# A change to a kernel

A Trainium2 kernel in Tile for eight cores. Each change is traced through the code before it is run; then its result is given, and at the end why.

## The inputs

From the reference program:

~~~python
D_MODEL = 1024
BATCH = 1
SEQ = 256
DEPTH = 1
RET_HEADS = 8
RET_QK_DIM = 64
RET_V_DIM = 128
RET_CHUNK = 128
ROPE_BASE = 10000.0
MOBA_HEADS = 8
MOBA_HEAD_DIM = 64
MOBA_BLOCK = 256
MOBA_TOPK = 3
MOBA_Q_CHUNK = 32
REL_BUCKETS = 32
REL_MAX_DIST = 2048
PEER_HEADS = 8
PEER_N_KEYS = 128
PEER_N_EXPERTS = PEER_N_KEYS * PEER_N_KEYS
PEER_QUERY_DIM = 256
PEER_TOPK = 16
PEER_TOKEN_CHUNK = 128
NORM_EPS = 1e-6
NEG_INF = -1e30
RET_QK_W = RET_HEADS * RET_QK_DIM
RET_V_W = RET_HEADS * RET_V_DIM
MOBA_W = MOBA_HEADS * MOBA_HEAD_DIM
IN_SIZES = (RET_QK_W, RET_QK_W, RET_V_W, RET_V_W, MOBA_W, MOBA_W, MOBA_W, D_MODEL, D_MODEL)
IN_WIDTH = sum(IN_SIZES)
kernel_name = "hybrid_retention_moba_peer_layer"
_drawn_inputs = setup_float32
def setup_float32(seed: int = 0) -> dict:
    key = jax.random.key(0)
    ks = jax.random.split(key, 14)
    f32 = jnp.float32
    nrm = lambda k, shape, scale: jax.random.normal(k, shape, f32) * scale
    return {
        "x": nrm(ks[0], (BATCH, SEQ, D_MODEL), 1.0),
        "mix_norm_g": 1.0 + nrm(ks[1], (DEPTH, D_MODEL), 0.1),
        "w_in": nrm(ks[2], (DEPTH, D_MODEL, IN_WIDTH), D_MODEL ** -0.5),
        "ret_w_branch": nrm(ks[3], (DEPTH, RET_V_W, D_MODEL), RET_V_W ** -0.5),
        "moba_q_gain": 1.0 + nrm(ks[4], (DEPTH, MOBA_HEAD_DIM), 0.1),
        "moba_k_gain": 1.0 + nrm(ks[5], (DEPTH, MOBA_HEAD_DIM), 0.1),
        "moba_w_branch": nrm(ks[6], (DEPTH, MOBA_W, D_MODEL), MOBA_W ** -0.5),
        "rel_bias": nrm(ks[7], (REL_BUCKETS, MOBA_HEADS), 0.5),
        "w_out": nrm(ks[8], (DEPTH, D_MODEL, D_MODEL), D_MODEL ** -0.5),
        "ffn_norm_g": 1.0 + nrm(ks[9], (DEPTH, D_MODEL), 0.1),
        "peer_w_q": nrm(ks[10], (DEPTH, D_MODEL, PEER_HEADS * PEER_QUERY_DIM), D_MODEL ** -0.5),
        "peer_sub_keys": nrm(ks[11], (DEPTH, PEER_HEADS, 2, PEER_N_KEYS, PEER_QUERY_DIM // 2), (PEER_QUERY_DIM // 2) ** -0.5),
        "peer_u": nrm(ks[12], (DEPTH, PEER_N_EXPERTS, D_MODEL), D_MODEL ** -0.5),
        "peer_v": nrm(ks[13], (DEPTH, PEER_N_EXPERTS, D_MODEL), D_MODEL ** -0.5),
    }
def setup_float32(seed=0):
    import zlib
    import numpy as np
    out = dict(_drawn_inputs(seed))
    spreads = {}
    factors = {'moba_q_gain': 6.11,
     'moba_k_gain': 5.314,
     'ffn_norm_g': 8.0,
     'peer_w_q': 3.923,
     'peer_sub_keys': 3.931,
     'peer_u': 4.33,
     'peer_v': 3.913}
    for name, (base, spread) in spreads.items():
        noise = np.random.default_rng([zlib.crc32(name.encode()), seed]).standard_normal(out[name].shape)
        drawn = base * np.exp(spread * noise) if base else spread * noise
        out[name] = __import__('jax').numpy.asarray(drawn.astype(out[name].dtype))
    for name, factor in factors.items():
        out[name] = (out[name] * factor).astype(out[name].dtype)
    return out
def setup_inputs():
    return {k: jnp.asarray(v).astype(jnp.bfloat16) for k, v in setup_float32(0).items()}
~~~

## The kernel

This version passes the check below.

~~~python
import math
import numpy as np
import ml_dtypes
import concourse.bass as bass
import concourse.tile as tile
from concourse import mybir
DT = mybir.dt
BF, F16, F32, U32, I32 = DT.bfloat16, DT.float16, DT.float32, DT.uint32, DT.int32
AF = mybir.ActivationFunctionType
OP = mybir.AluOpType
AX = mybir.AxisListType
ALL = ("core_a", "core_b", "hbm")
GROUPS = [list(range(8))]
EPS = 1e-6
NEG = -1e30
def input_shard_spec():
    return {
        "ret_w_branch": (None, None, ALL),
        "moba_w_branch": (None, None, ALL),
        "rel_bias": (None, ALL),
        "w_out": (None, None, ALL),
        "peer_w_q": (None, None, ALL),
        "peer_sub_keys": (None, ALL, None, None, None),
        "peer_u": (None, ALL, None),
        "peer_v": (None, ALL, None),
    }
def _tables():
    bf = ml_dtypes.bfloat16
    half = 32
    inv = np.float32(10000.0) ** (-np.arange(half, dtype=np.float32) / np.float32(half))
    ang = np.arange(256, dtype=np.float32)[:, None] * inv[None, :].astype(np.float32)
    c, s = np.cos(ang), np.sin(ang)
    rope = np.stack([np.concatenate([c, c], 1), np.concatenate([-s, s], 1)], 1)
    rope = rope.reshape(2, 128, 2, 64).transpose(1, 0, 2, 3)
    lg = np.log1p(-np.exp2(-5.0 - np.arange(8, dtype=np.float64)))
    rel = np.arange(256)[None, :] - np.arange(256)[:, None]
    dec = np.where(rel >= 0, np.exp(np.maximum(rel, 0)[None] * lg[:, None, None]), 0.0)
    dec = np.concatenate([dec[:, :128, :], dec[:, 128:, 128:]], 2) / 8
    n = np.arange(256)
    nf = np.maximum(n, 1).astype(np.float32)
    large = 16 + (np.log(nf / np.float32(16)) / np.float32(math.log(2048 / 16)) * np.float32(16)).astype(np.int32)
    bucket = np.where(n < 16, n, np.minimum(large, 31))
    oh = np.zeros((33, 384), np.float32)
    for m in range(384):
        if m <= 255:
            oh[bucket[255 - m], m] = 1
        else:
            oh[32, m] = 1
    eye = np.eye(128, dtype=np.float32)
    return dict(
        rope=np.ascontiguousarray(rope.astype(np.float16)),
        dec=dec.astype(np.float16),
        oh=oh.astype(bf),
        eye32=eye,
        eyes=np.stack([eye, eye[::-1]], 1).astype(bf),
        esel=np.concatenate([np.concatenate([np.zeros((128, 128 * c)), eye, np.zeros((128, 896 - 128 * c))], 1) for c in range(8)], 1).astype(bf),
        io16=np.tile(np.arange(128, dtype=np.float32), (128, 1)).astype(np.float16),
        iof=np.tile(np.arange(16, dtype=np.float32), (128, 1)),
    )
def kernel(tc, ins, outs):
    nc = tc.nc
    out = outs[0]
    tab = {k: nc.inline_tensor(v, name="tab_" + k) for k, v in _tables().items()}
    pid = nc.partition_id()
    ET = mybir.EngineType
    with (
        tc.sbuf_pool(name="big", bufs=1) as big,
        tc.sbuf_pool(name="wk", bufs=2) as wk,
        tc.sbuf_pool(name="ub", bufs=4) as ub,
        tc.psum_pool(name="tp", bufs=2) as tp,
        tc.psum_pool(name="mm", bufs=4) as mm,
        tc.psum_pool(name="pa", bufs=2) as pa,
        tc.tile_pool(name="dr", bufs=1, space=bass.MemoryType.DRAM) as dr,
        tc.manual_schedule(engines={ET.PE, ET.DVE, ET.Activation, ET.SP}),
    ):
        v, a, g, pe = nc.vector, nc.scalar, nc.gpsimd, nc.tensor
        def B(name, shape, dtype, tag=None):
            return big.tile(shape, dtype, name=name, tag=tag or name)
        def MM(name, shape=(128, 512), dtype=F32):
            return mm.tile(list(shape), dtype, name=name, tag="mm")
        def TP(name, shape, dtype):
            return tp.tile(list(shape), dtype, name=name, tag="tp")
        wz = B("wz", [128, 128], BF)
        v.memset(wz[:], 0.0)
        def warm(n):
            pwz = pa.tile([128, 512], F32, name="pwz", tag="pa")
            for _ in range(n):
                pe.matmul(pwz[:, 0:128], wz[:], wz[:], start=True, stop=True)
        warm(24)
        wrm = B("wrm", [128, 2], F32)
        v.memset(wrm[:], 0.0)
        a.activation(wrm[:, 1:2], wrm[:, 0:1], AF.Exp)
        x_sb = B("x_sb", [128, 2, 1024], BF)
        xv = ins["x"][0].rearrange("(a p) d -> p a d", p=128)
        eyes = B("eyes", [128, 2, 128], BF)
        oh = B("oh", [33, 384], BF)
        grow = B("grow", [11, 128], BF)
        v.memset(grow[:], 0.0)
        rb = B("rb", [33, 1], BF)
        v.memset(rb[32:33, :], NEG)
        nc.sync.dma_start(x_sb[:, 0, :], xv[:, 0, :])
        a.dma_start(eyes[:], tab["eyes"][:])
        a.dma_start(grow[0:8, :], ins["mix_norm_g"][0].rearrange("(k p) -> k p", p=128))
        nc.sync.dma_start(x_sb[:, 1, :], xv[:, 1, :])
        g.dma_start(rb[0:32, :], ins["rel_bias"][:])
        a.dma_start(oh[:], tab["oh"][:])
        g.dma_start(grow[8:9, :], ins["ffn_norm_g"][:, bass.ds(pid * 128, 128)])
        g.dma_start(grow[9:10, 0:64], ins["moba_q_gain"][:])
        g.dma_start(grow[10:11, 0:64], ins["moba_k_gain"][:])
        w_in = ins["w_in"][0].rearrange("(k p) n -> p k n", p=128)
        w_sb = B("w_sb", [128, 8, 832], BF, "t16")
        segs = [(3072, 64, 0), (3584, 64, 64), (0, 64, 128), (512, 64, 192), (4096, 64, 256),
                (1024, 128, 320), (2048, 128, 448), (4608, 128, 576), (5632, 128, 704)]
        def load_w(lo, hi):
            for src, wd, dst in segs[lo:hi]:
                nc.sync.dma_start(w_sb[:, :, dst:dst + wd], w_in[:, :, bass.ds(pid * wd + src, wd)])
        load_w(0, 2)
        w16 = B("w16", [1, 384], BF)
        wdram = dr.tile([1, 384], BF, name="wdram")
        hank = B("hank", [128, 256], BF)
        eye32 = B("eye32", [128, 128], F32)
        rope = B("rope", [128, 2, 2, 64], F16)
        dec = B("dec", [128, 384], F16)
        xo = B("xo", [128, 2, 128], BF)
        wr = B("wr", [128, 8, 128], BF)
        wm = B("wm", [128, 4, 128], BF)
        keys = B("keys", [128, 2, 128], BF)
        wq = B("wq", [128, 8, 256], BF)
        wo = B("wo", [128, 8, 128], BF)
        iof = B("iof", [128, 16], F32)
        io16 = B("io16", [128, 128], F16)
        iot = B("iot", [128, 128, 16], F16)
        u_in = ins["peer_u"][0].rearrange("(j p) d -> p j d", p=128)
        u_sb = {}
        v_sb = B("v_sb", [128, 16, 1024], BF)
        v_in = ins["peer_v"][0].rearrange("(j p) d -> p j d", p=128)
        gscr = dr.tile([1, 64], F16, name="gscr")
        ngate = [0]
        def gate(ap):
            n = ngate[0]
            ngate[0] += 1
            nc.sync.dma_start(gscr[0:1, 2 * n:2 * n + 2], ap)
        QCH = (0, 1, 2, 6, 7)
        u_q = ins["peer_u"][0].rearrange("(c e j) (q x) -> c q j e x", c=8, j=32, q=4)
        def load_u(c):
            ut = ub.tile([128, 2, 1024], BF, name="u_sb")
            if c in QCH:
                for q in range(4):
                    nc.sync.dma_start(ut[q * 32:(q + 1) * 32].rearrange("p t (e x) -> p (t e) x", e=4), u_q[c, q])
            else:
                nc.sync.dma_start(ut[:], u_in[:, 2 * c:2 * c + 2, :])
            u_sb[c] = ut
        ident, anti = eyes[:, 0, :], eyes[:, 1, :]
        id16 = B("id16", [128, 128], F16)
        g.tensor_copy(id16[:], ident)
        ones32 = B("ones32", [128, 128], F32)
        g.memset(ones32[:], 1.0)
        ones16 = B("ones16", [128, 128], F16)
        g.memset(ones16[:], 1.0)
        onesb = B("onesb", [128, 1], BF)
        g.memset(onesb[:], 1.0)
        nhalf = B("nhalf", [128, 4], F32)
        g.memset(nhalf[:], -0.5)
        def prsqrt(ap, add):
            v.tensor_scalar(ap, ap, add, None, OP.add)
            g.tensor_tensor(ap, ap, nhalf[:, 0:2], OP.pow)
        ss = B("ss", [128, 2], F32)
        rstd = B("rstd", [128, 2], F32)
        rsh = B("rsh", [128, 2], F32)
        e2 = B("e2", [128, 2], F32)
        def xsq(t):
            junk = wk.tile([128, 1024], BF, name="junk", bufs=1)
            a.activation(junk[:], x_sb[:, t, :], AF.Square, scale=1.0 / 32, accum_out=ss[:, t:t + 1])
        xsq(0)
        xsq(1)
        g.tensor_scalar(rstd[:], ss[:], EPS, None, OP.add)
        g.tensor_tensor(rstd[:], rstd[:], nhalf[:, 0:2], OP.pow)
        xgs = [B("xg%d" % t, [128, 8, 128], F32, "xg%d" % t) for t in range(2)]
        xh = B("xh", [128, 8, 256], F16, "t4a")
        xl = B("xl", [128, 8, 256], F16, "t4b")
        pts = []
        pg = MM("pg", (128, 16), BF)
        gT = B("gT", [128, 16], F32)
        gT2 = B("gT2", [128, 16], F32)
        pe.transpose(pg[:, 0:8], grow[0:8, :], ident[0:8, 0:8])
        v.tensor_copy(gT[:, 0:8], pg[:, 0:8])
        for t in range(2):
            pt = TP("pt", [128, 8, 128], BF)
            for k in range(8):
                pe.transpose(pt[:, k, :], x_sb[:, t, k * 128:(k + 1) * 128], ident)
            pts.append(pt)
        pw = MM("pw")
        pe.matmul(pw[0:1, 0:384], rb[:], oh[:], start=True, stop=True)
        warm(10)
        for t in range(2):
            v.tensor_tensor(xgs[t][:], pts[t][:], gT[:, 0:8, None].to_broadcast([128, 8, 128]), OP.mult)
            a.copy(xh[:, :, t * 128:(t + 1) * 128], xgs[t][:])
        a.copy(w16[:], pw[0:1, 0:384])
        nc.sync.dma_start(eye32[:], tab["eye32"][:])
        load_w(2, 4)
        nc.sync.dma_start(rope[:], tab["rope"][:])
        load_w(4, 6)
        nc.sync.dma_start(wdram[:], w16[:])
        nc.sync.dma_start(dec[:], tab["dec"][bass.ds(pid, 1)].rearrange("a p n -> p (a n)"))
        load_w(6, 7)
        hs_ = wdram[:]
        nc.sync.dma_start(hank[:], bass.AP(tensor=hs_.tensor, offset=hs_.offset, ap=[[1, 128], [1, 256]]))
        load_w(7, 9)
        nc.sync.dma_start(xo[:], xv[:, :, bass.ds(pid * 128, 128)])
        nc.sync.dma_start(wr[:], ins["ret_w_branch"][0].rearrange("(p k) n -> p k n", k=8))
        nc.sync.dma_start(wm[:], ins["moba_w_branch"][0].rearrange("(p k) n -> p k n", k=4))
        nc.sync.dma_start(keys[:], ins["peer_sub_keys"][0, 0].rearrange("c n d -> n c d"))
        nc.sync.dma_start(wq[:], ins["peer_w_q"][0].rearrange("(k p) n -> p k n", p=128))
        nc.sync.dma_start(wo[:], ins["w_out"][0].rearrange("(p k) n -> p k n", k=8))
        nc.sync.dma_start(io16[:], tab["io16"][:])
        nc.sync.dma_start(iof[:], tab["iof"][:])
        v.tensor_tensor(xl[:, :, 0:128], xgs[0][:], xh[:, :, 0:128], OP.subtract)
        v.tensor_scalar(e2[:], ss[:], EPS, EPS, OP.add, OP.mult)
        v.tensor_scalar(rsh[:], rstd[:], 0.5, None, OP.mult)
        v.tensor_tensor(xl[:, :, 128:256], xgs[1][:], xh[:, :, 128:256], OP.subtract)
        ts_ = [slice(t * 128, (t + 1) * 128) for t in range(2)]
        vv = B("vv", [128, 2, 192], F16)
        qkn = B("qkn", [128, 2, 128], F32)
        hq = [B("hq%d" % t, [128, 2], F32) for t in range(2)]
        rqk = B("rqk", [128, 2, 128], F16)
        psA = [MM("psA%d" % t) for t in range(2)]
        psBq = MM("psBq", (128, 2, 128))
        psBv = MM("psBv", (128, 2, 192))
        psBg = pa.tile([128, 2, 128], F32, name="psBg", tag="pa")
        def amm(t, src, start):
            for k in range(8):
                pe.matmul(psA[t][:, 0:128], src[:, k, ts_[t]], w_sb[:, k, 0:128], start=(start and k == 0), stop=(not start and k == 7))
        def bmm(ps, t, lo, hi):
            for k in range(8):
                pe.matmul(ps[:, t, :], xh[:, k, ts_[t]], w_sb[:, k, lo:hi], start=(k == 0), stop=(k == 7))
        diag = B("diag", [128, 2, 128], F32)
        gk = B("gk", [64, 1], F32)
        amm(0, xh, True)
        bmm(psBq, 0, 128, 256)
        a.activation(rqk[:, 0, :], psBq[:, 0, :], AF.Copy, scale=rstd[:, 0:1])
        amm(1, xh, True)
        pg2 = TP("pg2", (128, 16), BF)
        pe.transpose(pg2[:, 0:11], grow[:], ident[0:11, 0:11])
        v.tensor_copy(gT2[:, 0:11], pg2[:, 0:11])
        v.scalar_tensor_tensor(gk[:], gT2[0:64, 9:10], 0.125, gT2[0:64, 10:11], OP.mult, OP.mult)
        amm(0, xl, False)
        bmm(psBq, 1, 128, 256)
        def sqs(t):
            junk2 = wk.tile([128, 2, 64], F32, name="junk2")
            for c in range(2):
                a.activation(junk2[:, c, :], psA[t][:, c * 64:(c + 1) * 64], AF.Square, scale=0.125, accum_out=hq[t][:, c:c + 1])
        def hqp(t):
            v.tensor_scalar(hq[t][:], hq[t][:], e2[:, t:t + 1], None, OP.add)
            g.tensor_tensor(hq[t][:], hq[t][:], nhalf[:, 0:2], OP.pow)
        def qnorm(t):
            v.tensor_tensor(qkn[:, t, :].rearrange("p (c d) -> p c d", c=2),
                            psA[t][:, 0:128].rearrange("p (c d) -> p c d", c=2),
                            hq[t][:, :, None].to_broadcast([128, 2, 64]), OP.mult)
        m1 = B("m1", [128, 2, 2, 64], F32)
        m2 = B("m2", [128, 2, 2, 64], F32)
        rqk16 = B("rqk16", [128, 2, 2, 64], F16)
        def rotary(t, part):
            r3 = rqk[:, t, :].rearrange("p (c d) -> p c d", c=2)
            if part:
                v.tensor_tensor(rqk16[:, t], m1[:, t], m2[:, t], OP.add)
                return
            v.tensor_tensor(m1[:, t], r3, rope[:, t, 0:1, :].to_broadcast([128, 2, 64]), OP.mult)
            for h in range(2):
                o_, i_ = slice(h * 32, h * 32 + 32), slice(32 - h * 32, 64 - h * 32)
                v.tensor_tensor(m2[:, t, :, o_], r3[:, :, i_], rope[:, t, 1:2, o_].to_broadcast([128, 2, 32]), OP.mult)
        rotary(0, 0)
        sqs(0)
        a.activation(rqk[:, 1, :], psBq[:, 1, :], AF.Copy, scale=rstd[:, 1:2])
        amm(1, xl, False)
        rotary(0, 1)
        hqp(0)
        sqs(1)
        qT = B("qT", [64, 256], F32)
        kT = B("kT", [64, 256], F32)
        rT = B("rT", [64, 2, 256], F16)
        prt = TP("prt", [128, 2, 256], F16)
        pq = [TP("pqk0", [128, 256], F32), MM("pqk1", (128, 256))]
        def qkT(t, part):
            if part == 0:
                for c in range(2):
                    pe.transpose(pq[c][0:64, ts_[t]], qkn[:, t, c * 64:(c + 1) * 64], eye32[:])
                a.copy(qT[:, ts_[t]], pq[0][0:64, ts_[t]])
            else:
                v.tensor_scalar(kT[:, ts_[t]], pq[1][0:64, ts_[t]], gk[:], None, OP.mult)
        def rtT(t):
            for c in range(2):
                pe.transpose(prt[0:64, c, ts_[t]], rqk16[:, t, c, :], id16[:])
            a.copy(rT[:, :, ts_[t]], prt[0:64, :, ts_[t]])
        rtT(0)
        bmm(psBv, 0, 256, 448)
        rotary(1, 0)
        hqp(1)
        qnorm(0)
        rotary(1, 1)
        warm(4)
        a.activation(vv[:, 0, :], psBv[:, 0, :], AF.Copy, scale=rstd[:, 0:1])
        qkT(0, 0)
        rtT(1)
        bmm(psBv, 1, 256, 448)
        qnorm(1)
        qkT(0, 1)
        qkT(1, 0)
        qkT(1, 1)
        psr = pa.tile([128, 512], F32, name="psr", tag="pa")
        rs16 = B("rs16", [128, 384], F16)
        pe.matmul(psr[:, 0:256], rT[:, 1, 0:128], rT[:, 0, :], start=True, stop=True)
        pe.matmul(psr[:, 256:384], rT[:, 1, 128:256], rT[:, 0, 128:256], start=True, stop=True)
        a.activation(vv[:, 1, :], psBv[:, 1, :], AF.Copy, scale=rstd[:, 1:2])
        psS = [MM("psS%d" % t) for t in range(2)]
        def logits(t):
            n = 128 * (t + 1)
            pe.matmul(psS[t][:, 0:n], qT[:, t * 128:(t + 1) * 128], kT[:, 0:n], start=True, stop=False)
            pe.matmul(psS[t][:, 0:n], anti, hank[:, 256 - n:256], start=False, stop=True)
        nms = [wk.tile([128, 1], F32, name="nm") for _ in range(2)]
        zs = [wk.tile([128, 1], F32, name="z") for _ in range(2)]
        p32s = [wk.tile([128, 256], F32, name="p32") for _ in range(2)]
        p16s = [wk.tile([128, 256], F16, name="p16") for _ in range(2)]
        def smax(t):
            v.tensor_reduce(nms[t][:], psS[t][:, 0:128 * (t + 1)], AX.X, OP.max, negate=True)
        def sexp(t):
            n = 128 * (t + 1)
            a.activation(p32s[t][:, 0:n], psS[t][:, 0:n], AF.Exp, bias=nms[t][:], accum_out=zs[t][:])
        def snorm(t):
            n = 128 * (t + 1)
            v.reciprocal(zs[t][:], zs[t][:])
            v.tensor_scalar(p16s[t][:, 0:n], p32s[t][:, 0:n], zs[t][:], None, OP.mult)
        logits(0)
        v.tensor_tensor(rs16[:], psr[:, 0:384], dec[:], OP.mult)
        smax(0)
        sexp(0)
        logits(1)
        smax(1)
        sexp(1)
        pso = psr[:, 0:256].rearrange("p (t c) -> p t c", t=2)
        pe.matmul(pso[:, 0, :], rs16[:, 0:128], vv[:, 0, 64:192], start=True, stop=True)
        pe.matmul(pso[:, 1, :], rs16[:, 128:256], vv[:, 0, 64:192], start=True, stop=False)
        pe.matmul(pso[:, 1, :], rs16[:, 256:384], vv[:, 1, 64:192], start=False, stop=True)
        bmm(psBg, 0, 448, 576)
        bmm(psBg, 1, 448, 576)
        psG = [MM("psG%d" % c) for c in range(2)]
        def gates(c):
            for k in range(8):
                pe.matmul(psG[c][:, 0:256], w_sb[:, k, 576 + c * 128:704 + c * 128], xh[:, k, :], start=(k == 0), stop=(k == 7))
        gates(0)
        mvar = B("mvar", [128, 2, 2], F32)
        for t in range(2):
            st = wk.tile([128, 6], F32, name="st")
            v.bn_stats(st[:], pso[:, t, :])
            v.bn_aggr(mvar[:, t, :], st[:])
        prsqrt(mvar[:, :, 1], EPS)
        snorm(0)
        snorm(1)
        th = B("th", [128, 2, 128], F32)
        s1 = B("s1", [128, 2, 128], F32)
        for t in range(2):
            a.activation(th[:, t, :], psBg[:, t, :], AF.Tanh, scale=rsh[:, t:t + 1])
        for t in range(2):
            a.activation(diag[:, t, :], eye32[:], AF.Copy, scale=rstd[:, t:t + 1])
        pT = B("pT", [128, 3, 128], F16)
        ptp = TP("ptp", [128, 3, 128], F16)
        for t in range(2):
            for j in range(t + 1):
                pe.transpose(ptp[:, t + j, :], p16s[t][:, j * 128:(j + 1) * 128], id16[:])
        for t in range(2):
            v.scalar_tensor_tensor(s1[:, t, :], th[:, t, :], 1.0, psBg[:, t, :], OP.add, OP.mult)
        v.tensor_copy(pT[:], ptp[:])
        po = MM("po")
        pe.matmul(po[0:64, 0:128], vv[:, 0, 0:64], pT[:, 0, :], start=True, stop=True)
        pe.matmul(po[0:64, 128:256], vv[:, 0, 0:64], pT[:, 1, :], start=True, stop=False)
        pe.matmul(po[0:64, 128:256], vv[:, 1, 0:64], pT[:, 2, :], start=False, stop=True)
        atT = B("atT", [64, 256], F16)
        a.copy(atT[:], po[0:64, 0:256])
        grT = B("grT", [128, 256], F16)
        pgr = TP("pgr", [128, 2, 128], F16)
        gr = B("gr", [128, 2, 128], F16)
        on = B("on", [128, 2, 128], F32)
        for t in range(2):
            v.scalar_tensor_tensor(on[:, t, :], pso[:, t, :], mvar[:, t, 0:1], s1[:, t, :], OP.subtract, OP.mult)
        for t in range(2):
            v.tensor_scalar(gr[:, t, :], on[:, t, :], mvar[:, t, 1:2], rsh[:, t:t + 1], OP.mult, OP.mult)
            pe.transpose(pgr[:, t, :], gr[:, t, :], id16[:])
        v.tensor_copy(grT[:], pgr[:].rearrange("p a b -> p (a b)"))
        gate(grT[0:1, 0:2])
        load_u(0)
        load_u(1)
        prb = TP("prb", [128, 256], F32)
        for t in range(2):
            pe.matmul(prb[:, t * 128:(t + 1) * 128], ones32[:], diag[:, t, :], start=True, stop=True)
        rbc = B("rbc", [128, 256], F32)
        a.copy(rbc[:], prb[:])
        gates(1)
        gath_r = B("gath_r", [128, 8, 256], F16, "t4c")
        gath_a = B("gath_a", [128, 4, 256], F16, "t4d")
        with tc.collective(replica_groups=GROUPS, shared_outs=[gath_a[:], gath_r[:]], sems=2, stream="e1") as cc:
            cc.remote_dma_broadcast_einops(gath_a[:], atT[:], remote_sem=cc.sems[0], repeat="R (m k) f -> S (R m) k f", sizes=dict(k=4))
            cc.remote_dma_broadcast_einops(gath_r[:], grT[:], remote_sem=cc.sems[1], repeat="R (m k) f -> S (R m) k f", sizes=dict(k=8))
            cc.wait_inc(cc.sems[0], 16, acquire=[gath_a[:]])
            cc.wait_inc(cc.sems[1], 16, acquire=[gath_r[:]])
        tg = B("tg", [128, 2, 256], F32)
        for c in range(2):
            v.tensor_tensor(tg[:, c, :], psG[c][:, 0:256], rbc[:], OP.mult)
            a.activation(tg[:, c, :], tg[:, c, :], AF.Tanh, scale=0.5)
        xoT = B("xoT", [128, 256], F32)
        xog = B("xog", [128, 256], F32)
        gho = B("gho", [128, 1], F32)
        pxo = TP("pxo", [128, 256], BF)
        for t in range(2):
            pe.transpose(pxo[:, t * 128:(t + 1) * 128], xo[:, t, :], ident)
        a.copy(xoT[:], pxo[:])
        a.activation(xog[:], pxo[:], AF.Copy, scale=gT2[:, 8:9])
        a.activation(wrm[:, 1:2], wrm[:, 0:1], AF.Gelu)
        v.tensor_scalar(gho[:], gT2[:, 8:9], 0.5, None, OP.mult)
        uT = B("uT", [128, 4, 2048], F32)
        uTb = uT[:].bitcast(BF).rearrange("p q (e s) -> p q s e", s=2)
        def utrans(j, eng):
            ptu = TP("ptu", [128, 4, 128], F32)
            for q in range(4):
                pe.transpose(ptu[:, q, :], u_sb[j // 2][:, j % 2, :].bitcast(F32).rearrange("p (m y) -> p y m", y=4)[:, q], eye32[:])
            (v.tensor_copy if eng is v else a.copy)(uT[:, :, j * 128:(j + 1) * 128], ptu[:])
        def utq(j):
            v.transpose(uT[:, :, j * 128:(j + 1) * 128].rearrange("p b (e j) -> p e b j", e=4),
                        u_sb[j // 2][:, j % 2, :].bitcast(F32).rearrange("p (e i b) -> p e b i", e=4, b=4))
        keysT = B("keysT", [128, 2, 128], BF)
        wqT = B("wqT", [128, 2, 1024], BF)
        wqk = B("wqk", [128, 8, 256], F16)
        ptk = TP("ptk", [128, 2, 128], BF)
        for c in range(2):
            pe.transpose(ptk[:, c, :], keys[:, c, :], ident)
        v.tensor_copy(keysT[:], ptk[:])
        psz = MM("psz")
        psy = [MM("psy%d" % t, (128, 128)) for t in range(2)]
        for r in range(4):
            pe.matmul(psz[:, 0:256], wm[:, r, :], gath_a[:, r, :], start=(r == 0), stop=(r == 3))
        for t in range(2):
            for r in range(8):
                pe.matmul(psy[t][:], wr[:, r, :], gath_r[:, r, ts_[t]], start=(r == 0), stop=(r == 7))
        mb_ = B("mb_", [128, 256], F32)
        ma_ = B("ma_", [128, 256], F32)
        m16 = B("m16", [128, 256], F16)
        v.scalar_tensor_tensor(mb_[:], tg[:, 1, :], 1.0, psz[:, 0:256], OP.add, OP.mult)
        for t in range(2):
            v.scalar_tensor_tensor(ma_[:, ts_[t]], tg[:, 0, ts_[t]], 1.0, psy[t][:], OP.add, OP.mult)
            v.tensor_tensor(m16[:, ts_[t]], ma_[:, ts_[t]], mb_[:, ts_[t]], OP.add)
        gath_m = B("gath_m", [128, 8, 256], F16, "t4a")
        with tc.collective(replica_groups=GROUPS, shared_outs=[gath_m[:]], sems=1, stream="e2") as cc:
            cc.remote_dma_broadcast_einops(gath_m[:], m16[:], remote_sem=cc.sems[0], repeat="R (m k) f -> S (R m) k f", sizes=dict(k=8))
            cc.wait_inc(cc.sems[0], 16, acquire=[gath_m[:]])
        gate(m16[0:1, 0:2])
        load_u(2)
        def wqkp(k2):
            ps = MM("pwk", (128, 2, 256))
            for kk in range(2):
                for c in range(2):
                    k = k2 * 2 + kk
                    pe.matmul(ps[:, kk, c * 128:(c + 1) * 128], wqT[:, c, :].rearrange("p (m x) -> p x m", x=8)[:, k], keysT[:, c, :],
                              start=True, stop=True)
            a.copy(wqk[:, k2 * 2:k2 * 2 + 2, :], ps[:])
        for c in range(2):
            ptq = TP("ptq", [128, 8, 128], BF)
            for k in range(8):
                pe.transpose(ptq[:, k, :], wq[:, k, c * 128:(c + 1) * 128], ident)
            (v.tensor_copy if c else a.copy)(wqT[:, c, :], ptq[:].rearrange("p k d -> p (k d)"))
        wqkp(0)
        wqkp(1)
        for j in range(0, 4):
            utq(j)
        warm(12)
        px = [MM("px%d" % t, (128, 128)) for t in range(2)]
        for t in range(2):
            for r in range(8):
                pe.matmul(px[t][:], wo[:, r, :], gath_m[:, r, ts_[t]], start=(r == 0), stop=(r == 7))
        warm(16)
        x2 = B("x2", [128, 256], F32)
        x2h = B("x2h", [128, 256], F16)
        sq = B("sq", [128, 256], BF)
        pay = B("pay", [128, 256], F16)
        pss_ = B("pss_", [128, 2], F32)
        for t in range(2):
            v.scalar_tensor_tensor(pay[:, ts_[t]], px[t][:], gho[:], xog[:, ts_[t]], OP.mult, OP.add)
        for t in range(2):
            v.scalar_tensor_tensor(x2[:, ts_[t]], px[t][:], 0.5, xoT[:, ts_[t]], OP.mult, OP.add)
        a.activation(sq[:], x2[:], AF.Square, scale=1.0 / 32)
        pss2 = MM("pss2", (128, 2))
        for t in range(2):
            pe.matmul(pss2[:, t:t + 1], sq[:, t * 128:(t + 1) * 128], onesb[:], start=True, stop=True)
        v.tensor_scalar(pss_[:], pss2[:], EPS / 8, None, OP.add)
        gx = B("gx", [128, 8, 256], F16, "t4b")
        gxf = gx[:]
        gss = B("gss", [128, 8, 2], F32)
        with tc.collective(replica_groups=GROUPS, shared_outs=[gx[:], gss[:]], sems=2, stream="e2b") as cc:
            cc.remote_dma_broadcast_einops(gx[:], pay[:], remote_sem=cc.sems[0], repeat="R (k x) f -> S (R k) x f", sizes=dict(x=8))
            cc.remote_dma_broadcast_einops(gss[:], pss_[:], remote_sem=cc.sems[1], repeat="R p f -> S p R f")
            cc.wait_inc(cc.sems[0], 16, acquire=[gx[:]])
            cc.wait_inc(cc.sems[1], 16, acquire=[gss[:]])
        wqkp(2)
        wqkp(3)
        gate(pss_[0:1, 0:1].bitcast(F16))
        for c in range(3, 8):
            load_u(c)
        esel = B("esel", [128, 1024], BF)
        nc.sync.dma_start(esel[:], tab["esel"][:, bass.ds(pid * 1024, 1024)])
        a.copy(x2h[:], x2[:])
        for j in range(4, 6):
            utq(j)
        warm(6)
        r2 = B("r2", [128, 2], F32)
        v.tensor_reduce(r2[:], gss[:].rearrange("p r t -> p t r"), AX.X, OP.add)
        g.tensor_tensor(r2[:], r2[:], nhalf[:, 0:2], OP.pow)
        psc = [pa.tile([128, 512], F32, name="psc%d" % t, tag="pa") for t in range(2)]
        def scores(t):
            for k in range(8):
                pe.matmul(psc[t][:, 0:256], gxf[:, k, t * 128:(t + 1) * 128], wqk[:, k, :], start=(k == 0), stop=(k == 7))
        scores(0)
        diag2 = B("diag2", [128, 2, 128], F16, "diag")
        for t in range(2):
            v.tensor_scalar(diag2[:, t, :], id16[:], r2[:, t:t + 1], None, OP.mult)
        prb2 = TP("prb2", [128, 256], F32)
        for t in range(2):
            pe.matmul(prb2[:, t * 128:(t + 1) * 128], ones16[:], diag2[:, t, :], start=True, stop=True)
        r2bc = B("r2bc", [128, 256], F16)
        a.copy(r2bc[:], prb2[:])
        h2 = B("h2", [128, 8, 256], F16, "t4c")
        scores(1)
        utrans(6, a)
        idxT = [B("idxT%d" % t, [16, 8, 3, 16], F16) for t in range(2)]
        idx = [B("idx%d" % t, [128, 3, 16], F16) for t in range(2)]
        tk = [dict() for _ in range(2)]
        def topk_a(t):
            ps = psc[t]
            top = wk.tile([128, 2, 16], F32, name="top")
            tix = wk.tile([128, 2, 16], U32, name="tix")
            tif = wk.tile([128, 2, 16], F32, name="tif")
            srs = [wk.tile([128, 128], F32, name="sr%d" % c) for c in range(2)]
            sc = [ps[:, c * 128:(c + 1) * 128] for c in range(2)]
            for c in range(2):
                v.max(top[:, c, 0:8], sc[c])
            if t == 0:
                for k in range(0, 8, 2):
                    v.tensor_tensor(h2[:, k:k + 2, :], gxf[:, k:k + 2, :], r2bc[:, None, :].to_broadcast([128, 2, 256]), OP.mult)
            for c in range(2):
                v.match_replace(srs[c][:], top[:, c, 0:8], sc[c], -3e38)
            for c in range(2):
                v.max(top[:, c, 8:16], srs[c][:])
            cand = wk.tile([128, 112], F32, name="cand")
            v.tensor_tensor(cand[:, 0:64].rearrange("p (a b) -> p a b", b=16), top[:, 0, 0:4, None].to_broadcast([128, 4, 16]),
                            top[:, 1, None, :].to_broadcast([128, 4, 16]), OP.add)
            v.tensor_tensor(cand[:, 64:112].rearrange("p (a b) -> p a b", b=4), top[:, 0, 4:16, None].to_broadcast([128, 12, 4]),
                            top[:, 1, None, 0:4].to_broadcast([128, 12, 4]), OP.add)
            for c in range(2):
                v.max_index(tix[:, c, 0:8], top[:, c, 0:8], sc[c])
                v.max_index(tix[:, c, 8:16], top[:, c, 8:16], srs[c][:])
            v.tensor_copy(tif[:], tix[:])
            tk[t].update(tif=tif, cand=cand)
        def topk_m(t):
            cand = tk[t]["cand"]
            cf = cand[:]
            cr = wk.tile([128, 112], F32, name="cr")
            fin = wk.tile([128, 16], F32, name="fin")
            pos = wk.tile([128, 16], U32, name="pos")
            dlt = wk.tile([128, 16], F32, name="dlt")
            th2 = wk.tile([128, 16], F32, name="th2")
            rsc = wk.tile([128, 1], F32, name="rsc")
            v.max(fin[:, 0:8], cf)
            v.tensor_scalar(rsc[:], r2[:, t:t + 1], 0.5, None, OP.mult)
            v.match_replace(cr[:], fin[:, 0:8], cf, -3e38)
            v.max_index(pos[:, 0:8], fin[:, 0:8], cf)
            v.max(fin[:, 8:16], cr[:])
            v.tensor_scalar(dlt[:], fin[:], fin[:, 0:1], None, OP.subtract)
            v.max_index(pos[:, 8:16], fin[:, 8:16], cr[:])
            tk[t].update(pos=pos, th2=th2, dlt=dlt, rsc=rsc)
        def topk_b(t):
            tif, pos, th2 = (tk[t][n] for n in ("tif", "pos", "th2"))
            pk = wk.tile([128, 3, 16], F32, name="pk")
            ab = wk.tile([128, 2, 16], U32, name="ab")
            abf = wk.tile([128, 2, 16], F32, name="abf")
            z = wk.tile([128, 1], F32, name="z2")
            ex = wk.tile([128, 16], F32, name="ex")
            eq = [wk.tile([128, 16, 16], F32, name="eq") for _ in range(2)]
            v.tensor_scalar(ab[:, 0, :], pos[:], 4, None, OP.logical_shift_right)
            v.tensor_scalar(ab[:, 1, :], pos[:], 2, None, OP.logical_shift_right)
            v.tensor_scalar(ex[:], th2[:], -1.0, 1.0, OP.mult, OP.add)
            v.scalar_tensor_tensor(abf[:, 0, :], ab[:, 1, :], -12.0, ab[:, 0, :], OP.add, OP.max)
            v.reciprocal(ex[:], ex[:])
            v.tensor_scalar(abf[:, 1, :], abf[:, 0, :], -4.0, -48.0, OP.mult, OP.add)
            v.scalar_tensor_tensor(abf[:, 1, :], abf[:, 0, :], -16.0, abf[:, 1, :], OP.mult, OP.max)
            v.tensor_tensor(abf[:, 1, :], abf[:, 1, :], pos[:], OP.add)
            for c in range(2):
                v.tensor_tensor(eq[c][:], abf[:, c, :, None].to_broadcast([128, 16, 16]),
                                iof[:, None, :].to_broadcast([128, 16, 16]), OP.is_equal)
            v.scalar_tensor_tensor(ex[:], th2[:], 1.0, ex[:], OP.add, OP.mult, accum_out=z[:])
            for c in range(2):
                v.tensor_tensor(eq[c][:], eq[c][:], tif[:, c, None, :].to_broadcast([128, 16, 16]), OP.mult)
            v.reciprocal(z[:], z[:])
            v.tensor_reduce(pk[:, 0, :], eq[0][:], AX.X, OP.add)
            v.tensor_scalar(pk[:, 2, :], ex[:], z[:], None, OP.mult)
            v.tensor_reduce(pk[:, 1, :], eq[1][:], AX.X, OP.add)
            tk[t]["pk"] = pk
        def topk_t(t):
            a.activation(tk[t]["th2"][:], tk[t]["dlt"][:], AF.Tanh, scale=tk[t]["rsc"][:])
        def topk_c(t):
            pti = TP("pti", (128, 512), F32)
            for q in range(3):
                pe.transpose(pti[0:16, q * 128:(q + 1) * 128], tk[t]["pk"][:, q, :], eye32[:])
            a.copy(idxT[t][:].rearrange("k s q t -> k q s t"),
                   pti[0:16, 0:384].rearrange("k (q s t) -> k q s t", q=3, s=8))
            with tc.collective(replica_groups=GROUPS, shared_outs=[idx[t][:].rearrange("p q t -> p (q t)")], sems=1, stream="e3%d" % t) as cc:
                cc.remote_dma_broadcast_einops(idx[t][:].rearrange("p q t -> p (q t)"), idxT[t][:].rearrange("k s q t -> k (s q t)"),
                                               remote_sem=cc.sems[0], rearrange="R k (S f) -> S (R k) f")
                cc.wait_inc(cc.sems[0], 16, acquire=[idx[t][:].rearrange("p q t -> p (q t)")])
        AT = B("AT", [128, 16, 256], F16, "t16")
        def uphase(j0, j1):
            for j in range(j0, j1):
                ps = MM("psu")
                for k in range(8):
                    pe.matmul(ps[:, 0:256], uTb[:, k // 2, k % 2, j * 128:(j + 1) * 128], h2[:, k, :], start=(k == 0), stop=(k == 7))
                a.activation(AT[:, j, :], ps[:, 0:256], AF.Gelu)
        P1 = [B("P1%d" % t, [128, 128, 16], F16, "xg%d" % t) for t in range(2)]
        P2 = [B("P2%d" % t, [128, 128, 16], F16, ("x_sb", "wqT")[t]) for t in range(2)]
        gs = [B("gs%d" % t, [128, 8, 16, 16], F16, ("t4d", "t4a")[t]) for t in range(2)]
        grx = [B("grx%d" % t, [128, 8, 16, 16], F16, ("wq", "grx1")[t]) for t in range(2)]
        HT = [B("HT%d" % t, [128, 16, 128], F16, ("t4b", "t4d")[t]) for t in range(2)]
        def onehot(t, q):
            sl = slice(q * 8, q * 8 + 8)
            ib = [idx[t][:, n, None, sl].to_broadcast([128, 128, 8]) for n in range(3)]
            v.tensor_tensor(P1[t][:, :, sl], iot[:, :, sl], ib[0], OP.is_equal)
            v.tensor_tensor(P2[t][:, :, sl], iot[:, :, sl], ib[1], OP.is_equal)
            v.tensor_tensor(P1[t][:, :, sl], P1[t][:, :, sl], ib[2], OP.mult)
        def gphase(t, q):
            gv = gs[t][:].rearrange("p c j t -> p t (c j)")
            ps = MM("psg", (128, 4, 128))
            for i in range(4):
                pe.matmul(ps[:, i, :], P2[t][:, :, q * 4 + i], P1[t][:, :, q * 4 + i], start=True, stop=True)
            a.copy(gv[:, q * 4:q * 4 + 4, :], ps[:])
        def exch4(t):
            o_, i_ = [q[t][:].rearrange("p c j t -> p c (j t)") for q in (grx, gs)]
            with tc.collective(replica_groups=GROUPS, shared_outs=[o_], sems=1, stream="e4%d" % t) as cc:
                cc.remote_dma_broadcast_einops(o_, i_, remote_sem=cc.sems[0], rearrange="R p S f -> S p R f")
                cc.wait_inc(cc.sems[0], 16, acquire=[o_])
        def hphase(t, j0=0, j1=16):
            for j in range(j0, j1, 4):
                v.tensor_tensor(HT[t][:, j:j + 4, :].rearrange("p j (r t) -> p j r t", r=8),
                                AT[:, j:j + 4, t * 128:(t + 1) * 128].rearrange("p j (r t) -> p j r t", r=8),
                                grx[t][:, :, j:j + 4, :].rearrange("p r j t -> p j r t"), OP.mult)
        accs = {}
        pieces = {(t, h): (h * 512, 512, 0) for t in range(2) for h in range(2)}
        pieces[1, 1] = (512, 448, 0)
        pieces[1, 2] = (960, 64, 1)
        def vmm(t, h, j0, j1):
            lo, w, _ = pieces[t, h]
            if j0 == 0:
                accs[t, h] = pa.tile([128, 512], F32, name="ac", tag="pa")
                pe.matmul(accs[t, h][:, 0:w], x2h[:, t * 128:(t + 1) * 128], esel[:, lo:lo + w], start=True, stop=False)
            for j in range(j0, j1):
                pe.matmul(accs[t, h][:, 0:w], HT[t][:, j, :], v_sb[:, j, lo:lo + w], start=False, stop=(j == 15))
        def vout(t, h):
            lo, w, direct = pieces[t, h]
            part = wk.tile([128, 512], BF, name="part")
            a.copy(part[:, 0:w], accs[t, h][:, 0:w])
            if direct:
                ri = B("rid", [128, 8, w], BF, "wr")[:]
            else:
                ri = wk.tile([128, 512], BF, name="ri")[:, 0:w].rearrange("p (r c) -> p r c", r=8)
            with tc.collective(replica_groups=GROUPS, shared_outs=[ri], sems=1, stream="e5%d%d" % (t, h)) as cc:
                if direct:
                    cc.remote_dma_broadcast_einops(ri, part[:, 0:w], remote_sem=cc.sems[0], repeat="R p c -> S p R c")
                else:
                    cc.remote_dma_broadcast_einops(ri, part[:, 0:w], remote_sem=cc.sems[0], rearrange="R p (S c) -> S p R c")
                cc.wait_inc(cc.sems[0], 16, acquire=[ri])
            accs[t, h] = ri
        def tail(t, h):
            lo, w, direct = pieces[t, h]
            ri = accs[t, h]
            c = w if direct else w // 8
            ps = MM("prd", (128, c))
            for r in range(8):
                pe.matmul(ps[:], ident, ri[:, r, :], start=(r == 0), stop=(r == 7))
            red = wk.tile([128, 128], BF, name="red")
            v.tensor_copy(red[:, 0:c], ps[:])
            if direct:
                nc.sync.dma_start(out[0, t * 128:(t + 1) * 128, lo:lo + w], red[:, 0:c])
                return
            fo = wk.tile([128, 512], BF, name="fo")[:, 0:w].rearrange("p (r c) -> p r c", r=8)
            with tc.collective(replica_groups=GROUPS, shared_outs=[fo], sems=1, stream="e6%d%d" % (t, h)) as cc:
                cc.remote_dma_broadcast_einops(fo, red[:, 0:c], remote_sem=cc.sems[0], repeat="R p c -> S p R c")
                cc.wait_inc(cc.sems[0], 16, acquire=[fo])
            nc.sync.dma_start(out[0, t * 128:(t + 1) * 128, lo:lo + w], fo.rearrange("p r c -> p (r c)"))
        topk_a(0)
        topk_m(0)
        def uu(j, tr=True, io=True):
            uphase(j, j + 1)
            if tr:
                uextra(j)
        def uextra(j):
            if j + 7 < 12:
                utrans(j + 7, a)
            if j < 4:
                a.copy(iot[:, j * 32:(j + 1) * 32, :], io16[:, j * 32:(j + 1) * 32, None].to_broadcast([128, 32, 16]))
        def load_v(c):
            nc.sync.dma_start(v_sb[:, 2 * c:2 * c + 2, :], v_in[:, 2 * c:2 * c + 2, :])
        load_v(0)
        load_v(1)
        uu(0)
        uphase(1, 2)
        topk_t(0)
        uextra(1)
        topk_b(0)
        uu(2)
        uu(3)
        uphase(4, 5)
        topk_c(0)
        uextra(4)
        gate(idx[0][0:1, 0, 0:2])
        for c in range(2, 5):
            load_v(c)
        topk_a(1)
        for j in range(5, 8):
            uu(j)
        for q in range(2):
            onehot(0, q)
        gphase(0, 0)
        gphase(0, 1)
        for j in range(12, 16):
            utq(j)
        topk_m(1)
        uu(8)
        uu(9)
        topk_t(1)
        gphase(0, 2)
        gphase(0, 3)
        exch4(0)
        gate(gs[0][0:1, 7, 15, 14:16])
        load_v(5)
        topk_b(1)
        for j in range(10, 13):
            uu(j)
        topk_c(1)
        gate(idxT[1][0:1, 7, 2, 0:2])
        load_v(6)
        load_v(7)
        hphase(0, 0, 12)
        for j in range(13, 16):
            uu(j)
        onehot(1, 0)
        hphase(0, 12, 16)
        onehot(1, 1)
        vmm(0, 0, 0, 9)
        gphase(1, 0)
        gphase(1, 1)
        vmm(0, 0, 9, 16)
        gphase(1, 2)
        gphase(1, 3)
        vout(0, 0)
        exch4(1)
        vmm(0, 1, 0, 16)
        vout(0, 1)
        hphase(1)
        tail(0, 0)
        vmm(1, 0, 0, 16)
        vout(1, 0)
        tail(0, 1)
        vmm(1, 1, 0, 16)
        vout(1, 1)
        tail(1, 0)
        vmm(1, 2, 0, 16)
        vout(1, 2)
        tail(1, 1)
        tail(1, 2)
~~~

## The check

Each version is built for the chip and then run in the instruction-level simulator with its race detector on. The run must end, and the outputs must be finite and agree with the reference within bounds. A version can fail by a data race, a semaphore race, a deadlock, NaN or inf, wrong values, a read of memory that it has not written, or a refusal by the build. The simulator fills memory that was never written with NaN and refuses most reads of bytes that still belong to an earlier tile. Tile gives a tile its slot at its first write; tiles of one tag take their slots in the order in which the code first writes them, while other ready work may be reordered; a deadlock over slots is found when the kernel is built.

## Change 1, to the kernel above

~~~diff
--- before.py
+++ after.py
@@ -129,27 +129,32 @@
         wo = B("wo", [128, 8, 128], BF)
         iof = B("iof", [128, 16], F32)
         io16 = B("io16", [128, 128], F16)
-        iot = B("iot", [128, 128, 16], F16)
         u_in = ins["peer_u"][0].rearrange("(j p) d -> p j d", p=128)
         u_sb = {}
         v_sb = B("v_sb", [128, 16, 1024], BF)
         v_in = ins["peer_v"][0].rearrange("(j p) d -> p j d", p=128)
         gscr = dr.tile([1, 64], F16, name="gscr")
+        gscr32 = dr.tile([1, 64], F32, name="gscr32")
         ngate = [0]
         def gate(ap):
             n = ngate[0]
             ngate[0] += 1
-            nc.sync.dma_start(gscr[0:1, 2 * n:2 * n + 2], ap)
-        QCH = (0, 1, 2, 6, 7)
+            if ap.dtype == F32:
+                nc.sync.dma_start(gscr32[0:1, n:n + 1], ap)
+            else:
+                nc.sync.dma_start(gscr[0:1, 2 * n:2 * n + 2], ap)
+        QCH = (0, 1, 2, 7)
         u_q = ins["peer_u"][0].rearrange("(c e j) (q x) -> c q j e x", c=8, j=32, q=4)
-        def load_u(c):
-            ut = ub.tile([128, 2, 1024], BF, name="u_sb")
+        def load_u(c, lo=0, hi=4):
+            if c not in u_sb:
+                u_sb[c] = ub.tile([128, 2, 1024], BF, name="u_sb")
+            ut = u_sb[c]
             if c in QCH:
-                for q in range(4):
+                for q in range(lo, hi):
                     nc.sync.dma_start(ut[q * 32:(q + 1) * 32].rearrange("p t (e x) -> p (t e) x", e=4), u_q[c, q])
             else:
-                nc.sync.dma_start(ut[:], u_in[:, 2 * c:2 * c + 2, :])
-            u_sb[c] = ut
+                for h in range(lo // 2, hi // 2):
+                    nc.sync.dma_start(ut[:, h, :], u_in[:, 2 * c + h, :])
         ident, anti = eyes[:, 0, :], eyes[:, 1, :]
         id16 = B("id16", [128, 128], F16)
         g.tensor_copy(id16[:], ident)
@@ -157,6 +162,8 @@
         g.memset(ones32[:], 1.0)
         ones16 = B("ones16", [128, 128], F16)
         g.memset(ones16[:], 1.0)
+        x2f = B("x2f", [128, 2, 1024], F16)
+        g.memset(x2f[:], 0.0)
         onesb = B("onesb", [128, 1], BF)
         g.memset(onesb[:], 1.0)
         nhalf = B("nhalf", [128, 4], F32)
@@ -214,6 +221,7 @@
         nc.sync.dma_start(wo[:], ins["w_out"][0].rearrange("(p k) n -> p k n", k=8))
         nc.sync.dma_start(io16[:], tab["io16"][:])
         nc.sync.dma_start(iof[:], tab["iof"][:])
+        load_u(0, 0, 3)
         v.tensor_tensor(xl[:, :, 0:128], xgs[0][:], xh[:, :, 0:128], OP.subtract)
         v.tensor_scalar(e2[:], ss[:], EPS, EPS, OP.add, OP.mult)
         v.tensor_scalar(rsh[:], rstd[:], 0.5, None, OP.mult)
@@ -452,6 +460,7 @@
             cc.wait_inc(cc.sems[0], 16, acquire=[gath_m[:]])
         gate(m16[0:1, 0:2])
         load_u(2)
+        load_u(3, 0, 2)
         def wqkp(k2):
             ps = MM("pwk", (128, 2, 256))
             for kk in range(2):
@@ -499,12 +508,15 @@
             cc.wait_inc(cc.sems[1], 16, acquire=[gss[:]])
         wqkp(2)
         wqkp(3)
-        gate(pss_[0:1, 0:1].bitcast(F16))
-        for c in range(3, 8):
+        gate(pay[0:1, 254:256])
+        load_u(3, 2, 4)
+        for c in range(4, 8):
             load_u(c)
-        esel = B("esel", [128, 1024], BF)
-        nc.sync.dma_start(esel[:], tab["esel"][:, bass.ds(pid * 1024, 1024)])
         a.copy(x2h[:], x2[:])
+        pxr = MM("pxr", (128, 2, 128))
+        for t in range(2):
+            pe.matmul(pxr[:, t, :], x2h[:, ts_[t]], id16[:], start=True, stop=True)
+        a.copy(x2f[:, :, bass.ds(pid * 128, 128)], pxr[:])
         for j in range(4, 6):
             utq(j)
         warm(6)
@@ -527,8 +539,9 @@
         h2 = B("h2", [128, 8, 256], F16, "t4c")
         scores(1)
         utrans(6, a)
-        idxT = [B("idxT%d" % t, [16, 8, 3, 16], F16) for t in range(2)]
-        idx = [B("idx%d" % t, [128, 3, 16], F16) for t in range(2)]
+        utrans(7, a)
+        idxT = [B("idxT%d" % t, [16, 8, 3, 16], F32) for t in range(2)]
+        idx = [B("idx%d" % t, [128, 3, 16], F32) for t in range(2)]
         tk = [dict() for _ in range(2)]
         def topk_a(t):
             ps = psc[t]
@@ -619,22 +632,20 @@
                 for k in range(8):
                     pe.matmul(ps[:, 0:256], uTb[:, k // 2, k % 2, j * 128:(j + 1) * 128], h2[:, k, :], start=(k == 0), stop=(k == 7))
                 a.activation(AT[:, j, :], ps[:, 0:256], AF.Gelu)
-        P1 = [B("P1%d" % t, [128, 128, 16], F16, "xg%d" % t) for t in range(2)]
-        P2 = [B("P2%d" % t, [128, 128, 16], F16, ("x_sb", "wqT")[t]) for t in range(2)]
+        P1 = [B("P1%d" % t, [128, 16, 128], F16, "xg%d" % t) for t in range(2)]
+        P2 = [B("P2%d" % t, [128, 16, 128], F16, ("x_sb", "wqT")[t]) for t in range(2)]
         gs = [B("gs%d" % t, [128, 8, 16, 16], F16, ("t4d", "t4a")[t]) for t in range(2)]
         grx = [B("grx%d" % t, [128, 8, 16, 16], F16, ("wq", "grx1")[t]) for t in range(2)]
         HT = [B("HT%d" % t, [128, 16, 128], F16, ("t4b", "t4d")[t]) for t in range(2)]
         def onehot(t, q):
-            sl = slice(q * 8, q * 8 + 8)
-            ib = [idx[t][:, n, None, sl].to_broadcast([128, 128, 8]) for n in range(3)]
-            v.tensor_tensor(P1[t][:, :, sl], iot[:, :, sl], ib[0], OP.is_equal)
-            v.tensor_tensor(P2[t][:, :, sl], iot[:, :, sl], ib[1], OP.is_equal)
-            v.tensor_tensor(P1[t][:, :, sl], P1[t][:, :, sl], ib[2], OP.mult)
+            for i in range(q * 4, q * 4 + 4):
+                v.tensor_scalar(P2[t][:, i, :], io16[:], idx[t][:, 1, i:i + 1], None, OP.is_equal)
+                v.tensor_scalar(P1[t][:, i, :], io16[:], idx[t][:, 0, i:i + 1], idx[t][:, 2, i:i + 1], OP.is_equal, OP.mult)
         def gphase(t, q):
             gv = gs[t][:].rearrange("p c j t -> p t (c j)")
             ps = MM("psg", (128, 4, 128))
             for i in range(4):
-                pe.matmul(ps[:, i, :], P2[t][:, :, q * 4 + i], P1[t][:, :, q * 4 + i], start=True, stop=True)
+                pe.matmul(ps[:, i, :], P2[t][:, q * 4 + i, :], P1[t][:, q * 4 + i, :], start=True, stop=True)
             a.copy(gv[:, q * 4:q * 4 + 4, :], ps[:])
         def exch4(t):
             o_, i_ = [q[t][:].rearrange("p c j t -> p c (j t)") for q in (grx, gs)]
@@ -648,19 +659,18 @@
                                 grx[t][:, :, j:j + 4, :].rearrange("p r j t -> p j r t"), OP.mult)
         accs = {}
         pieces = {(t, h): (h * 512, 512, 0) for t in range(2) for h in range(2)}
-        pieces[1, 1] = (512, 448, 0)
-        pieces[1, 2] = (960, 64, 1)
+        pieces[1, 1] = (512, 384, 0)
+        pieces[1, 2] = (896, 128, 1)
         def vmm(t, h, j0, j1):
             lo, w, _ = pieces[t, h]
             if j0 == 0:
                 accs[t, h] = pa.tile([128, 512], F32, name="ac", tag="pa")
-                pe.matmul(accs[t, h][:, 0:w], x2h[:, t * 128:(t + 1) * 128], esel[:, lo:lo + w], start=True, stop=False)
             for j in range(j0, j1):
-                pe.matmul(accs[t, h][:, 0:w], HT[t][:, j, :], v_sb[:, j, lo:lo + w], start=False, stop=(j == 15))
+                pe.matmul(accs[t, h][:, 0:w], HT[t][:, j, :], v_sb[:, j, lo:lo + w], start=(j == 0), stop=(j == 15))
         def vout(t, h):
             lo, w, direct = pieces[t, h]
             part = wk.tile([128, 512], BF, name="part")
-            a.copy(part[:, 0:w], accs[t, h][:, 0:w])
+            v.tensor_tensor(part[:, 0:w], accs[t, h][:, 0:w], x2f[:, t, lo:lo + w], OP.add)
             if direct:
                 ri = B("rid", [128, 8, w], BF, "wr")[:]
             else:
@@ -691,15 +701,10 @@
             nc.sync.dma_start(out[0, t * 128:(t + 1) * 128, lo:lo + w], fo.rearrange("p r c -> p (r c)"))
         topk_a(0)
         topk_m(0)
-        def uu(j, tr=True, io=True):
+        def uu(j):
             uphase(j, j + 1)
-            if tr:
-                uextra(j)
-        def uextra(j):
-            if j + 7 < 12:
-                utrans(j + 7, a)
-            if j < 4:
-                a.copy(iot[:, j * 32:(j + 1) * 32, :], io16[:, j * 32:(j + 1) * 32, None].to_broadcast([128, 32, 16]))
+            if j + 8 < 14:
+                utrans(j + 8, a)
         def load_v(c):
             nc.sync.dma_start(v_sb[:, 2 * c:2 * c + 2, :], v_in[:, 2 * c:2 * c + 2, :])
         load_v(0)
@@ -707,47 +712,47 @@
         uu(0)
         uphase(1, 2)
         topk_t(0)
-        uextra(1)
+        utrans(9, a)
         topk_b(0)
         uu(2)
         uu(3)
         uphase(4, 5)
         topk_c(0)
-        uextra(4)
-        gate(idx[0][0:1, 0, 0:2])
+        utrans(12, a)
+        gate(idx[0][0:1, 0, 0:1])
         for c in range(2, 5):
             load_v(c)
         topk_a(1)
-        for j in range(5, 8):
+        for j in range(5, 9):
             uu(j)
-        for q in range(2):
+        for q in range(4):
             onehot(0, q)
+        topk_m(1)
+        uu(9)
+        topk_t(1)
+        utq(14)
+        utq(15)
+        topk_b(1)
         gphase(0, 0)
         gphase(0, 1)
-        for j in range(12, 16):
-            utq(j)
-        topk_m(1)
-        uu(8)
-        uu(9)
-        topk_t(1)
+        uu(10)
         gphase(0, 2)
         gphase(0, 3)
         exch4(0)
         gate(gs[0][0:1, 7, 15, 14:16])
         load_v(5)
-        topk_b(1)
-        for j in range(10, 13):
-            uu(j)
+        uu(11)
+        uu(12)
         topk_c(1)
-        gate(idxT[1][0:1, 7, 2, 0:2])
+        gate(idxT[1][0:1, 7, 2, 0:1])
         load_v(6)
         load_v(7)
         hphase(0, 0, 12)
         for j in range(13, 16):
             uu(j)
-        onehot(1, 0)
         hphase(0, 12, 16)
-        onehot(1, 1)
+        for q in range(4):
+            onehot(1, q)
         vmm(0, 0, 0, 9)
         gphase(1, 0)
         gphase(1, 1)
@@ -757,8 +762,8 @@
         vout(0, 0)
         exch4(1)
         vmm(0, 1, 0, 16)
+        hphase(1)
         vout(0, 1)
-        hphase(1)
         tail(0, 0)
         vmm(1, 0, 0, 16)
         vout(1, 0)
~~~

### Trace

1. Hunks in order.
   - `iot` and `esel` go. `gscr32` (DRAM, F32) arrives and `gate` picks a scratch by dtype.
   - `QCH` loses 6. `load_u` takes `lo, hi` and creates its tile once.
   - `x2f` [128,2,1024] F16 is zeroed on GpSimd.
   - `load_u(0, 0, 3)` comes early; `load_u(3)` is split in two; the third gate reads `pay`.
   - `pxr` (tag "mm") is copied into `x2f` at `pid*128`.
   - `utrans(7)` moves up. `idx` and `idxT` become F32. `P1`, `P2` become [128,16,128].
   - `onehot` becomes 16 pairs of `tensor_scalar`.
   - Pieces become 384/128. `vmm` loses its residual matmul, and `vout` adds `x2f` on VectorE.
   - The order of u-phase, top-k, `gphase` and `hphase(1)` changes.

2. Removed names. Every use of `iot` was in `onehot` or `uextra`; `esel` was used only in `vmm`. All go, and each `uextra` call is replaced by `utrans(9)`, `utrans(12)` or `uu`. No dangling name remains.

3. Gates. n runs 0 `grT`, 1 `m16`, 2 `pay`, 3 `idx[0]`, 4 `gs[0]`, 5 `idxT[1]`. The F32 sources have one element and go to `gscr32[0:1, 3:4]` and `[0:1, 5:6]`. The F16 ones have two and go to pairs 0:2, 2:4, 4:6, 8:10. Shapes and dtypes match, so no cast DMA arises, and `pay` 254:256 lies in its 256 columns.

4. Are the u chunks complete? `load_u(0, 0, 3)` writes partitions 0–95, then `load_u(0)` rewrites all four quarters of the same tile with the same data. These are DMA writes to one tile, which the tracker orders. Chunk 3 is not in `QCH`: (0,2) gives h=0, (2,4) gives h=1. Chunks 4, 5, 6 take h=0,1; chunk 7 takes four quarters. Each byte is written under the right tile before its transpose.

5. Does the layout match the transpose used? `utq` serves 0–3, 4–5, 14, 15, that is chunks 0, 1, 2, 7, which is `QCH`. `utrans` serves 6, 7 up front, 8 by `uu(0)`, 9, 10 by `uu(2)`, 11 by `uu(3)`, 12, then 13 by `uu(5)`; `uu(6)` gives 14, excluded by `< 14`. Thus chunks 3–6 are natural layout throughout. In the quarter layout column e*32+j holds expert c*256+t*128+e*32+j, and partition q*32+i holds word (q*32+i)*4+b; `utrans` puts word m*4+q on partition m. The two agree. All of `uT` 0–15 precedes its `uphase`.

6. Slots of "u_sb" (4). Chunks 0–3 fill them; `load_u(3, 0, 2)` uses the fourth, still free. Chunk 4 waits for `utq(0),(1)`, 5 for `utq(2),(3)`, 6 for `utq(4),(5)`, 7 for `utrans(6),(7)`. Could SP block something those need? They depend on chunk loads issued before, on `eye32`, and in engine order on scores and the gx exchange; none needs a later SP load. `utq(14)` waits on chunk 7, after that release. No cycle.

7. The residual. `x2h` is [feature of this core, token]. `pxr[:, t, :] = x2h[:, ts].T @ id16` gives [token, feature], 256 fp32 in one bank, each half a lone start=True matmul. The PSUM page of the Trainium skill says `first_mm` clears bits, not data, so the first half survives the second. The ACT copy writes `x2f[:, :, pid*128 : +128]`, at most 896..1023, in bounds.

8. Who writes the other columns of `x2f`? `g.memset(x2f[:], 0.0)` covers the entire tile. The memset and the ACT copy overlap in the one tile, and `vout` reads that same tile, so dependencies follow. Summed over eight cores each column receives its x2 once, as the selection matrix gave. The register-offset output on ACT uses the same `bass.ds(pid*128, ...)` form as DMAs on other queues; 256-byte steps are aligned, and SBUF is legal for ACT. How the builder materialises `pid` on ACT is not printed.

9. `vmm`: start is now `j == 0`. Only calls with j0=0 include it: `vmm(0,0,0,9)` opens, (9,16) continues with False, j=15 stops. `gphase` between them uses "mm" banks, so no other `first_mm` clears the "pa" bank. `vout` has one PSUM input and one SBUF input, output BF16 to SBUF: the limit of one PSUM tensor input holds.

10. `onehot`. The scalars `idx[t][:, n, i:i+1]` are F32 [128,1], both the same dtype as VectorE needs; `io16` is 0..127 in F16, exact. P2 equals the comparison with row 1; P1 is comparison with row 0 times row 2. Loop: q=0 covers 0–3, q=3 covers 12–15, and both t call four q. `gphase` reads `[:, q*4+i, :]`, the matching index. The F32 exchange maps 8*48 columns to S blocks of 48, as before, with both sides F32.

11. Tag sizes: P1 and P2 are still 4096 bytes. Old readers of `xg`, `x_sb`, `wqT` are all earlier. `rid` is 8*128*2 = 2048 bytes, equal to `wr`. SBUF change: −4096−2048+4096+96*2+768*2 = −320 bytes.

12. Correct the last sum's idx term: each `idx` grows 96 to 192 bytes, so two add 192, and two `idxT` add 1536; the total −320 stands.

13. Order under the manual schedule. VectorE: `onehot(0)`, `topk_m(1)`, `utq(14),(15)`, `topk_b(1)`. `onehot(0)` waits for idx[0], sent after `topk_c(0)`, which needs only earlier `topk_b(0)`. `topk_b(1)` waits for ACT's `topk_t(1)`, placed after `uu(9)` and before the `gphase` copies. `hphase(0,0,12)` follows `uu(11)`, so AT 0–11 exist.

14. End of kernel. `hphase(1)` precedes `vout(0,1)` on VectorE. It needs exchange e41, fed by `gphase(1,*)` on PE and ACT, which need `onehot(1)`, earlier. `HT[1]` takes t4d after `gs[0]` has been sent. "pa" takes acc(0,0), acc(0,1); acc(1,0) waits for `vout(0,0)`, acc(1,1) for `vout(0,1)`. On PE, `vmm(0,1)` precedes both waits, so no loop closes.

15. Pieces: 512..896 gives c=48 per core; 896..1024 goes direct with prd, red of width 128. Every output column is written once.

16. Forecast: no fault follows from the printed lines. The riskiest new access is the ACT write of `x2f` at a runtime offset, closed by the full memset and same-tile tracking; the residual doubt is the builder's handling of that operand.

Verdict before the run: it passes the check (chance of passing: 86 in 100).

### Result

The version passed the check.

## Why change 1 passed

A near version produced NaN or inf:

~~~text
concourse.bass_interp.WorkerFailure: Worker process crashed during simulation: 7 (exit code 1)
Worker 7 raised bass_rust.NonfiniteError: idxT1_803 has 1 nan elements, 50%
~~~

From that version to this one:

~~~diff
--- before.py
+++ after.py
@@ -135,9 +135,13 @@
         v_in = ins["peer_v"][0].rearrange("(j p) d -> p j d", p=128)
         gscr = dr.tile([1, 64], F16, name="gscr")
+        gscr32 = dr.tile([1, 64], F32, name="gscr32")
         ngate = [0]
         def gate(ap):
             n = ngate[0]
             ngate[0] += 1
-            nc.sync.dma_start(gscr[0:1, 2 * n:2 * n + 2], ap)
+            if ap.dtype == F32:
+                nc.sync.dma_start(gscr32[0:1, n:n + 1], ap)
+            else:
+                nc.sync.dma_start(gscr[0:1, 2 * n:2 * n + 2], ap)
         QCH = (0, 1, 2, 7)
         u_q = ins["peer_u"][0].rearrange("(c e j) (q x) -> c q j e x", c=8, j=32, q=4)
@@ -716,5 +720,5 @@
         topk_c(0)
         utrans(12, a)
-        gate(idx[0][0:1, 0, 0:1].bitcast(F16))
+        gate(idx[0][0:1, 0, 0:1])
         for c in range(2, 5):
             load_v(c)
@@ -741,5 +745,5 @@
         uu(12)
         topk_c(1)
-        gate(idxT[1][0:1, 7, 2, 0:1].bitcast(F16))
+        gate(idxT[1][0:1, 7, 2, 0:1])
         load_v(6)
         load_v(7)
~~~

The new F32 `idxT` is where this change could most easily break. The gate after `topk_c(1)` reads `idxT[1][0:1, 7, 2, 0:1]`. Row 2 is `pk[:, 2, :]`, a normalised weight whose low mantissa bits can take any value.

The near version sent that word through `.bitcast(F16)`. One four-byte weight then counts as two fp16 elements. The low half is NaN whenever its five exponent bits are all ones and its fraction is nonzero. The message fits exactly: "idxT1_803 has 1 nan elements, 50%", one of two. Which half was NaN is not printed; likely the low one, because the high half of a positive fp32 weight of at most 1 reads as a finite fp16.

Here the gate passes the F32 element itself, and `if ap.dtype == F32:` sends it to `gscr32[0:1, n:n + 1]`. The finite weight stays finite. Both ends are F32, so the SP DMA needs no cast, which the Trainium skill's DMA page reserves for GpSimd.

The deciding rule, that a DMA source is tested for NaN in the dtype it is read as, comes from the message. On a chip the near copy would likely be harmless (not run), since no printed line reads `gscr`.

The trace in hindsight. The forecast was right. Step 3 decided the point that the near version settles: its pairing of F32 sources with one-element `gscr32` slots matches the code. It closed on shape, dtype and casts, and never asked whether the gated bits are finite in the dtype read, so the near failure's cause was not tested. The sum recounts: −4096 − 2048 + 4096 + 192 + 1536 = −320 bytes.

Step 8 left the handling of `pid` in an ACT output to unprinted builder lines. The pass settles that for build and simulator, along with the slot and exchange orders of steps 6, 13 and 14. Chip behaviour is not run.

To carry over. When a buffer widens from F16 to F32 and a small ordering DMA still reads it, check which dtype that DMA reads it as: half of a finite fp32 word can be an fp16 NaN to the checker.
